# A change to a kernel

A Trainium2 kernel in Tile. Each change is traced through the code before it is run; then its result is given, and at the end why.

## The inputs

From the reference program:

~~~python
D_MODEL = 1024
BATCH = 1
SEQ = 512
DEPTH = 1
N_META = 16
CHUNK = 128
PAD = CHUNK - N_META
RET_HEADS = 4
RET_DK = D_MODEL // RET_HEADS
RET_DV = 2 * RET_DK
SB_HEADS = D_MODEL // 64
SB_DH = 64
D_FF = -(-8 * D_MODEL // (3 * 256)) * 256
ROPE_BASE = 10000.0
NORM_EPS = 1e-6
GN_EPS = 1e-5
PROJ_SPLIT = (
    RET_HEADS * RET_DK,
    RET_HEADS * RET_DK,
    RET_HEADS * RET_DV,
    RET_HEADS * RET_DV,
    SB_HEADS * SB_DH,
    SB_HEADS * SB_DH,
    SB_HEADS * SB_DH,
    D_MODEL,
    D_MODEL,
)
PROJ_WIDTH = sum(PROJ_SPLIT)
HEAD_DIM = 64
MIX_WIDTH = D_MODEL
W_A = MIX_WIDTH // 2
W_B = MIX_WIDTH - W_A
N_HEADS_A = W_A // HEAD_DIM
N_HEADS_B = W_B // HEAD_DIM
CONV_A_WIDTH = 3
CONV_B_WIDTH = 31
IN_PROJ_WIDTH = 3 * W_A + 2 * W_B
D_FF_2 = ((8 * D_MODEL // 3 + 255) // 256) * 256
RMS_EPS = 1e-6
LN_EPS = 1e-5
_drawn_inputs = setup_inputs
def setup_inputs(seed=0):
    out = dict(first_inputs(seed))
    for name, value in second_inputs(seed + 1).items():
        if name != "x":
            out[name + "_2"] = value
    return out
def setup_inputs(seed=0):
    import zlib
    import numpy as np
    out = dict(_drawn_inputs(seed))
    spreads = {}
    factors = {'norm_mix_post': 2.669,
     'norm_ffn_pre': 2.716,
     'norm_ffn_post': 12.965,
     'conv_b_bias_2': 43.416,
     'ln_b_gain_2': 155.24,
     'ln_b_bias_2': 200.0,
     'pre_mix_norm_2': 4.566,
     'post_mix_norm_2': 15.38,
     'pre_ffn_norm_2': 3.675,
     'post_ffn_norm_2': 17.784,
     'meta_tokens_2': 2.678}
    for name, (base, spread) in spreads.items():
        noise = np.random.default_rng([zlib.crc32(name.encode()), seed]).standard_normal(out[name].shape)
        drawn = base * np.exp(spread * noise) if base else spread * noise
        out[name] = __import__('jax').numpy.asarray(drawn.astype(out[name].dtype))
    for name, factor in factors.items():
        out[name] = (out[name] * factor).astype(out[name].dtype)
    return out
~~~

## The kernel

This version passes the check below. Parts that the changes do not touch are left out, as marked.

~~~python
from contextlib import ExitStack
import numpy as np
import concourse.bass as bass
import concourse.tile as tile
from concourse import mybir
from concourse.masks import make_identity
F32 = mybir.dt.float32
F32R = mybir.dt.float32r
BF16 = mybir.dt.bfloat16
AF = mybir.ActivationFunctionType
ALU = mybir.AluOpType
PSUM = bass.MemoryType.PSUM
D = 1024
T = 512
NM = 16
L = T + NM
H_R = 4
# ... lines 18 to 23 stand in the diff
    return ("B", name, r0, nk, c0, ncol)
def _feat(name, c0):
# ... lines 26 to 37 stand in the diff
        if m < 8:
            p.append(_feat("w_in", GB + 128 * m))
    for h in range(H_R):
        for base in (RQ, RK):
            for d in range(2):
                p.append(_feat("w_in", base + 256 * h + 128 * d))
        if h > 0:
            for mm in range(4):
                p.append(("R", "w_ret_out", 512 * (h - 1), mm))
        for base in (RV, RG):
            for b in range(2):
                for kk in range(2):
                    p.append(_blk("w_in", 512 * kk, 4, base + 512 * h + 256 * b, 256))
    for mm in range(4):
        p += [_feat("w_in", GA + 256 * mm), _feat("w_in", GA + 256 * mm + 128)]
        p.append(("R", "w_ret_out", 512 * (H_R - 1), mm))
    for k in range(8):
        p.append(_blk("w_out", 128 * k, 1, 0, 1024))
    for f in range(FT):
        p.append(_feat("w_ffn_in", 128 * f))
        p.append(_feat("w_ffn_in", 2816 + 128 * f))
    for hf in range(2):
        for kk in range(11):
            p.append(_blk("w_ffn_out", 256 * kk, 2, 512 * hf, 512))
    for i in range(4):
        p.append(_feat("w_in_2", 1536 + 128 * i))
        p.append(_feat("w_in_2", 2048 + 128 * i))
    for i in range(4):
        p.append(_feat("w_in_2", 512 + 128 * i))
        p.append(_feat("w_in_2", 1024 + 128 * i))
        p.append(_feat("w_in_2", 128 * i))
    for k in range(8):
        p.append(_blk("w_out_2", 128 * k, 1, 0, 1024))
    for f in range(FT):
        p.append(_feat("w_gate_2", 128 * f))
        p.append(_feat("w_up_2", 128 * f))
    for hf in range(2):
        for kk in range(11):
            p.append(_blk("w_down_2", 256 * kk, 2, 512 * hf, 512))
    return p
def pack_weights(inputs, plan):
    out = np.empty((len(plan), 128, 1024), np.float32)
    for i, s in enumerate(plan):
        w = inputs[s[1]][0]
        if s[0] == "B":
            _, _, r0, nk, c0, ncol = s
            a = w[r0:r0 + 128 * nk, c0:c0 + ncol].reshape(nk, 128, ncol).transpose(1, 0, 2)
        else:
            _, _, r0, mm = s
            a = w[r0:r0 + 512, 256 * mm:256 * mm + 256].reshape(4, 128, 2, 128).transpose(1, 2, 0, 3)
        out[i] = a.reshape(128, 1024)
    return out
def shape_constants():
    half = D // H_R // 2
    inv = np.float32(10000.0) ** (-np.arange(half, dtype=np.float32) / np.float32(half))
    ang = (np.arange(L, dtype=np.float32)[None, :] * inv.astype(np.float32)[:, None]).astype(np.float32)
    rot = np.stack([np.cos(ang.astype(np.float64)), np.sin(ang.astype(np.float64))], 1).astype(np.float32)
# ... lines 95 to 99 left out
    s = np.arange(NM)[None, :, None]
    decm = np.exp(log_g * (t + NM - s)) * scale
    mask = np.where(np.arange(128)[None, :] >= np.arange(128)[:, None], -1e30, 0.0)
    return rot, dec.astype(np.float32), decm.astype(np.float32), mask.astype(np.float32)
class Order:
    def __init__(self):
        self.now, self.n, self.tasks = 0.0, 0, []
        self.clock, self.ready = {}, {}
    def op(self, engine, cost, outs, ins):
# ... lines 109 to 115 stand in the diff
        self.now += self.left(*tiles)
    def spawn(self, gen, delay=0.0):
        t = [self.now + delay, self.n, gen, False]
        self.n += 1
        self.tasks.append(t)
        return t
    def later(self, delay, fn):
        def gen():
            fn()
            return
            yield
        return self.spawn(gen(), delay)
    def _next(self):
        return min((t for t in self.tasks), key=lambda t: (t[0], t[1]), default=None)
    def tick(self):
        while True:
            t = self._next()
            if t is None or t[0] > self.now:
                return
            self._advance(t)
    def _advance(self, t):
        try:
            d = next(t[2])
            t[0] = self.now + max(d, 1.0)
# ... lines 140 to 142 left out
    def until(self, cond):
        while not cond():
            t = self._next()
            self.now = max(self.now, t[0])
            self._advance(t)
    def done(self, t):
        self.until(lambda: t[3])
class Engine:
    def __init__(self, engine, order, name):
        self.engine, self.order, self.name = engine, order, name
    def cost(self, op, out, ins, kw):
        n = 1
# ... lines 155 to 161 stand in the diff
        if self.name == "pool":
            return 470.0 if op == "tensor_tensor" else 60.0 + 0.5 * n
        sb = [x for x in ins if x.tensor.space != PSUM]
        m = max([n] + [int(np.prod(x.shape[1:])) for x in ins])
        if op in ("tensor_copy", "tensor_scalar") and len(sb) == len(ins):
            return 70.0 + 0.52 * m
        return 70.0 + 1.04 * m + (60.0 if op == "scalar_tensor_tensor" and len(sb) == len(ins) else 0.0)
    def __getattr__(self, op):
        f = getattr(self.engine, op)
# ... lines 171 to 178 left out
class Stream:
    def __init__(self, sync, act, vec, order, raw, pool_hi, pool_lo, src, plan, load_ahead):
        self.sync, self.act, self.vec, self.order, self.raw, self.pools, self.src, self.plan = sync, act, vec, order, raw, (pool_hi, pool_lo), src, plan
        self.load_ahead = load_ahead
        self.n_raw = self.n_split = self.n_got = 0
        self.raws, self.parts, self.place = {}, {}, {}
    def load(self, upto):
        while self.n_raw < min(upto, len(self.plan)):
            t = self.raw.tile([128, 1024], F32, tag="wr", name="wr")
            self.sync.dma_start(out=t, in_=self.src[self.n_raw])
            self.raws[self.n_raw] = t
            self.n_raw += 1
    def split(self, upto, wait=True):
        while self.n_split < min(upto, len(self.plan)):
            self.load(self.n_split + 1)
            n = self.n_split
            raw = self.raws.pop(n)
            pools = self.place.get(n, self.pools)
            hi = pools[0].tile([128, 1024], F32R, tag="wh", name="wh")
            lo = pools[1].tile([128, 1024], F32R, tag="wl", name="wl")
            self.act.activation(hi, raw, AF.Copy)
            def low(hi=hi, lo=lo, raw=raw):
                self.vec.tensor_tensor(lo, raw, hi.bitcast(F32), op=ALU.subtract)
            if wait:
                low()
            self.parts[n] = (hi, lo, None if wait else self.order.later(self.order.left(hi) - 100.0, low))
            self.n_split += 1
    def ahead(self, n):
        self.split(self.n_got + n, wait=False)
    def get(self, spec, ahead=2):
        assert self.plan[self.n_got] == spec, (self.plan[self.n_got], spec)
        self.split(self.n_got + 1)
        hi, lo, t = self.parts.pop(self.n_got)
        if t and not t[3]:
            self.order.tasks.remove(t)
            next(t[2], None)
            t[3] = True
        self.split(self.n_got + 1 + ahead, wait=False)
        self.load(self.n_split + self.load_ahead)
        self.n_got += 1
        self.order.need(hi)
        return hi, lo
def body(tc, io, plan):
    nc = tc.nc
    with ExitStack() as ctx:
        pers = ctx.enter_context(tc.tile_pool(name="pers", bufs=1))
        rawp = ctx.enter_context(tc.tile_pool(name="rawp", bufs=3))
        whp = ctx.enter_context(tc.tile_pool(name="whp", bufs=4))
        wlp = ctx.enter_context(tc.tile_pool(name="wlp", bufs=4))
        gpool = ctx.enter_context(tc.tile_pool(name="gpool", bufs=2))
        stat = ctx.enter_context(tc.tile_pool(name="stat", bufs=8))
        ctx.enter_context(tc.manual_schedule())
        od = Order()
        act, vec, pool, sync = (Engine(x, od, n) for x, n in (
            (nc.scalar, "act"), (nc.vector, "vec"), (nc.gpsimd, "pool"), (nc.sync, "dma")))
        ws = Stream(sync, act, vec, od, rawp, whp, wlp, io["w"], plan, 2)
        A = slice(None)
        def cs(c0, n):
# ... lines 237 to 243 stand in the diff
        def mm3(out, a, b, start, stop):
            mm(out, a[0], b[0], start, False)
            mm(out, a[0], b[1], False, False)
# ... lines 247 to 252 stand in the diff
        def split(hi, lo, src):
            act.activation(hi, src, AF.Copy)
            vec.tensor_tensor(lo, src, hi.bitcast(F32), op=ALU.subtract)
        def load_g(i):
            g = gpool.tile([128, 1024], F32, tag="g", name="g")
            sync.dma_start(out=g, in_=io["g"][i])
            return g
        def small(tag, n=1):
            return stat.tile([128, n], F32, tag=tag, name=tag)
        def rstd_var(v, P=128):
            r = small("rstd")
            pool.tensor_tensor(r[:P], v, mhalf[:P], op=ALU.pow)
            return r[:P]
        def rstd(ssq, n, eps, P=128):
            v = small("var")
            vec.tensor_scalar(v[:P], ssq, 1.0 / n, eps, op0=ALU.mult, op1=ALU.add)
            return rstd_var(v[:P], P)
        def add_ss(a, b, P=128):
            s = small("ssum")
            vec.tensor_tensor(s[:P], a, b, op=ALU.add)
            return s[:P]
        def to_hT(hn, P, col0, pspool, tag, extra=None):
            for hf in range(2):
                ps = pspool.tile([128, 512], F32, tag=tag, name="ps_t")
                v = ps.rearrange("p (k t) -> p k t", k=4)[:, :, 0:P]
                for k in range(4):
                    transpose(v[:, k, :], hn[:P, cs(512 * hf + 128 * k, 128)])
                ks = cs(4 * hf, 4)
                hi, lo = hT_hi[:, ks, cs(col0, P)], hT_lo[:, ks, cs(col0, P)]
                split(hi, lo, v)
# ... lines 283 to 290 stand in the diff
                act.activation(hn[:P, cs(512 * hf, 512)], x[:, cs(512 * hf, 512)], AF.Square, accum_out=s[:P])
                ss.append(s[:P])
            r = rstd(add_ss(ss[0], ss[1], P), 1024, 1e-6, P)
            yield od.left(r) - 300.0
            for hf in range(2):
                c = cs(512 * hf, 512)
                vec.scalar_tensor_tensor(hn[:P, c], x[:, c], r, g[:P, c], op0=ALU.mult, op1=ALU.mult)
            yield od.left(hn) - 600.0
            to_hT(hn, P, col0, pspool, tag, extra)
# ... lines 300 to 304 left out
        def finish(c, first, src, t, g, dst, then):
# ... lines 306 to 309 left out
            yield od.left(r) - 300.0
            for i, p in enumerate((first[0], t)):
                d = dst[:, cs(512 * i, 512)]
                vec.scalar_tensor_tensor(d, p, r, d, op0=ALU.mult, op1=ALU.add)
            yield from then(c)
        def featT(w, outs, act, nk=8):
            wv = [x.rearrange("p (k c) -> p k c", c=128) for x in w]
            for ps, c0, n in outs:
                for k in range(nk):
                    od.tick()
                    mm3(ps, pr(wv, A, k, A), pr(act, A, k, cs(c0, n)), k == 0, k == nk - 1)
        def xfeat(spec, P, act=None, act0=NM):
            w = ws.get(spec)
            ps = P.tile([128, 512], F32, tag="mm", name="ps_x")
            featT(w, [(ps, act0, T)], act or hT)
            return ps
        def lfeat(spec, P):
            w = ws.get(spec)
            ps = [P.tile([128, 512], F32, tag="mm", name="ps_l") for _ in range(2)]
            featT(w, [(ps[0][:, 0:HALF], 0, HALF), (ps[1][:, 0:HALF], HALF, HALF)], hT)
            return [x[:, 0:HALF] for x in ps]
        def zeroed(tp, shape, n):
            ts = [tp.tile(shape, F32R, name="st%d" % i, tag="st%d_%d" % (i, shape[1])) for i in range(n)]
            for t in ts:
                pool.memset(t.bitcast(F32), 0.0)
            return ts
        def stack(t, hi2, lo, src):
# ... lines 337 to 356 stand in the diff
                    wk = pr(w[k // 4], A, k % 4, A)
                    if k:
                        mm(ps[0:16, 0:256], mst[:, k, 0:16], wk[1], False, False)
                    mm(ps[0:48, 0:256], mst[:, k, :], wk[0], k == 0, k == 7)
                    if not k:
                        mm(ps[0:16, 0:256], mst[:, k, 0:16], wk[1], False, False)
                ma = mwork.tile([16, 256], F32, tag="ma", name="ma")
                act.activation(ma, ps[32:48, 0:256], AF.Copy)
                mb = mwork.tile([16, 256], F32, tag="mb", name="mb")
                vec.tensor_tensor(mb, ma, ps[0:16, 0:256], op=ALU.add)
                emit_m(mb)
        mixer1 = ExitStack()
        mwork = mixer1.enter_context(tc.tile_pool(name="mwork", bufs=1))
        mst = mixer1.enter_context(tc.tile_pool(name="mstp", bufs=1)).tile([128, 8, 48], F32R, name="mst")
# ... lines 371 to 380 stand in the diff
        ident = pers.tile([128, 128], F32, name="ident")
        make_identity(nc, ident)
        mhalf = pers.tile([128, 1], F32, name="mhalf")
        pool.memset(mhalf, -0.5)
        pool.memset(mst.bitcast(F32), 0.0)
        hT_hi = pers.tile([128, 8, L], F32R, name="hT_hi")
        hT_lo = pers.tile([128, 8, L], F32R, name="hT_lo")
        hT = (hT_hi, hT_lo)
        ysb_stack = ExitStack()
        ysb, sgb, sgp = [], {}, []
        def open_ysb():
            p = ysb_stack.enter_context(tc.tile_pool(name="ysbp", bufs=1, side="right"))
            ysb.extend([p.tile([128, 8, 512], F32R, name="ysb_hi"), p.tile([128, 8, 512], F32R, name="ysb_lo")])
            sgp.append(ysb_stack.enter_context(tc.tile_pool(name="sgp", bufs=4, side="right")))
        def gate_b(m, pool):
            ps = xfeat(_feat("w_in", GB + 128 * m), pool)
            sgb[m] = sgp[0].tile([128, 512], F32, tag="sgb", name="sgb")
# ... lines 398 to 424 stand in the diff
                rows = cs(64 * hh, 64)
                W = NM + 128 * (i + 1)
                be = S.tile([128, L], F32, tag="be", name="be", bufs=4)
                om = S.tile([128, L + 2], F32, tag="om", name="om", bufs=2)
                for a0, a1 in ([(0, W)] if W <= 512 else [(HALF, L), (0, HALF)]):
                    z = PZ.tile([128, 512], F32, tag="z", name="z")
                    zz = z[:, 0:a1 - a0]
                    mm(zz, q[hh][:, cs(128 * i, 128)], k[hh][:, a0:a1], True, False)
                    if a1 == W:
                        mm(z[:, W - 128 - a0:W - a0], identb, maskb, False, False)
                    mm(zz, q[hh][rows, cs(128 * i, 128)], klo[rows, a0:a1], False, True)
# ... lines 436 to 442 left out
            def stage_b(hd, i, be):
                if i == 0:
                    st["aT"] = [S.tile([128, 1920], F32R, tag=n, name=n) for n in ("aT_hi", "aT_lo")]
                    st["tm"] = P.tile([128, 512], F32, tag="tm", name="tm")
                aT, tm = st["aT"], st["tm"]
                tr = P.tile([128, 512], F32, tag="tr", name="tr")
                for j in range(i + 1):
                    transpose(tr[:, cs(128 * j, 128)], be[:, cs(NM + 128 * j, 128)])
                transpose(tm[0:16, cs(128 * i, 128)], be[:, 0:NM])
                n = i + 1
                d = [x[:, 128 * i:128 * i + 384 * n].rearrange("p (j c) -> p j c", c=384)[:, :, 0:128] for x in aT]
                split(d[0], d[1], tr[:, 0:128 * n].rearrange("p (j c) -> p j c", c=128))
                if i == 3:
                    stack(aMs[hd % 2], 32, 64, tm[0:16, :])
# ... lines 457 to 472 stand in the diff
                y2 = st["y2"]
                act.activation(y2[rows], av[64:128], AF.Copy)
                vec.tensor_tensor(y2[rows], y2[rows], av[0:64], op=ALU.add)
                if hh == 1:
                    split(ysb[0][:, p], ysb[1][:, p], y2)
                st["heads"] = hd + 1
            def stick(spacing):
                units = [(hd, i) for hd in range(16) for i in range(4)]
                na, nb, started, bes = 0, 0, -1e9, {}
                free = {"z": 0.0, "tr": 0.0, "av": 0.0}
                heads = []
                while st["heads"] < 16:
                    if heads and od.left(*heads[0][1:]) == 0.0 and free["av"] <= od.now:
                        hd, aT = heads[0][0], heads.pop(0)[1:3]
                        stage_c(hd, aT)
                        free["av"] = od.clock["vec"] + 100.0
                    elif nb < na and od.left(bes[nb]) == 0.0 and free["tr"] <= od.now and len(heads) < 2:
# ... lines 490 to 492 left out
                        if i == 3:
                            heads.append((hd, st["aT"][0], st["aT"][1], aMs[hd % 2]))
                        nb += 1
                    elif (na < len(units) and na - nb < 4 and units[na][0] // 2 in qkv and started + spacing <= od.now
                          and free["z"] <= od.now):
                        started = od.now
                        bes[na] = stage_a(*units[na])
                        free["z"] = od.clock["act"] + 100.0
                        na += 1
                    yield 150.0
            maskf = SC.tile([128, 128], F32, name="maskf")
            sync.dma_start(out=maskf, in_=io["mask"])
            maskb = SC.tile([128, 128], BF16, name="maskb")
            vec.tensor_copy(maskb, maskf)
# ... lines 507 to 524 stand in the diff
                    act.activation(q[n][a], ps[a], AF.Copy)
                    vec.tensor_tensor(q[n][b], ps[a], q[n][a].bitcast(F32), op=ALU.subtract)
                k = [S.tile([128, L], F32R, tag="sk%d" % n, name="sk") for n in range(2)]
                klo = S.tile([128, L], F32R, tag="sklo", name="sklo")
                for i, ps in enumerate(lfeat(_feat("w_in", SK + 128 * p), P2)):
                    for n in range(2):
                        a, b, c = cs(64 * n, 64), cs(64 - 64 * n, 64), cs(HALF * i, HALF)
                        act.activation(k[n][a, c], ps[a], AF.Copy)
# ... lines 533 to 540 stand in the diff
        macc = mixer1.enter_context(tc.tile_pool(name="macc", bufs=1))
        msb = macc.tile([128, 8, 512], F32, name="msb")
        with tc.tile_pool(name="BP", bufs=4, space=PSUM) as BP:
            for m in range(8):
                ps = xfeat(_feat("w_sb_out", 128 * m), BP, act=ysb, act0=0)
                vec.tensor_tensor(msb[:, m], sgb.pop(m), ps, op=ALU.mult)
                if m < 4:
# ... lines 548 to 557 left out
        rot = R.tile([128, 2, L], F32, name="rot")
        sync.dma_start(out=rot, in_=io["rot"])
        cos, sin = rot[:, 0], rot[:, 1]
        rvm, sM = zeroed(R, [80, 512], 2)
        off = [0, 512, 896, 1152]
        def rotate(ps1, ps2, dst, c0, s0, n):
# ... lines 564 to 569 left out
            act.activation(dst[0][:, 0, cs(s0, n)], ts[0], AF.Copy)
            vec.tensor_tensor(ts[2], ts[2], ts[3], op=ALU.add)
            act.activation(dst[0][:, 1, cs(s0, n)], ts[2], AF.Copy)
# ... lines 573 to 575 left out
        def scores(q, k, sT, dec, decm):
            for j in (0, 1, 2, 3, -1):
                t0, r = max(j, 0) * 128, (16 if j < 0 else 128)
                k0 = 0 if j < 0 else NM + 128 * j
                n = T - t0
                ps = R2.tile([128, 512], F32, tag="s", name="ps_s")
                for d in range(2):
                    mm3(ps[0:r, 0:n], pr(k, A, d, cs(k0, r)), pr(q, A, d, slice(t0, T)), d == 0, d == 1)
                tA = R.tile([128, 512], F32, tag="tA", name="ts", bufs=6)
                vec.tensor_tensor(tA[0:r, 0:n], ps[0:r, 0:n], (decm if j < 0 else dec)[0:r, 0:n], op=ALU.mult)
                if j < 0:
                    stack(sM, 32, 64, tA[0:16])
                else:
                    split(sT[0][:, cs(off[j], n)], sT[1][:, cs(off[j], n)], tA[:, 0:n])
                yield max(2500.0, od.left(ps))
        def outputs(sT, v, y):
            for i in range(4):
                ps = R2.tile([128, 512], F32, tag="y", name="ps_y", bufs=2)
                for j in range(i + 1):
                    mm3(ps, pr(sT, A, cs(off[j] + 128 * (i - j), 128)), pr(v, A, j, A), j == 0, False)
                mm(ps, sM[:, cs(128 * i, 128)], rvm, False, True)
# ... lines 597 to 601 left out
                yield od.left(r)
                vec.tensor_scalar(y[:, i], ps, mv[:, 0:1], r, op0=ALU.subtract, op1=ALU.mult)
                yield 300.0
        def turn(y):
            for c in range(4):
# ... lines 607 to 609 left out
                split(yT[0][:, :, cs(128 * c, 128)], yT[1][:, :, cs(128 * c, 128)],
                      ps.rearrange("p (e t) -> p e t", e=4))
                yield max(1500.0, od.left(yT[1]))
        def ret_out(h, mm_, then):
            w = [x.rearrange("p (m k c) -> p m k c", m=2, k=4) for x in ws.get(("R", "w_ret_out", 512 * h, mm_))]
            for m2 in range(2):
                ps = RP.tile([128, 512], F32, tag="mm", name="ps_r")
                for e in range(4):
                    od.tick()
                    mm3(ps, pr(w, A, m2, e, A), pr(yT, A, e, A), e == 0, e == 3)
                then(2 * mm_ + m2, ps)
        def ret_first(m, ps):
            act.activation(ret[:, m], ps, AF.Copy)
# ... lines 623 to 625 left out
        for h in range(H_R):
            dec = R.tile([128, T], F32, tag="dec", name="dec")
            sync.dma_start(out=dec, in_=io["dec"][h])
            decm = R.tile([16, T], F32, tag="decm", name="decm")
            sync.dma_start(out=decm, in_=io["decm"][h])
            q = [R.tile([128, 2, T], F32R, tag="qk", name="rq", bufs=4) for _ in range(2)]
            k = [R.tile([128, 2, L], F32R, tag="qk", name="rk", bufs=4) for _ in range(2)]
            ps1 = xfeat(_feat("w_in", RQ + 256 * h), RP)
            ps2 = xfeat(_feat("w_in", RQ + 256 * h + 128), RP)
            rotate(ps1, ps2, q, NM, 0, T)
            ps1 = lfeat(_feat("w_in", RK + 256 * h), RP)
            ps2 = lfeat(_feat("w_in", RK + 256 * h + 128), RP)
            for i in range(2):
                rotate(ps1[i], ps2[i], k, HALF * i, HALF * i, HALF)
            if h > 0:
                od.done(turned)
# ... lines 642 to 645 left out
            scored = od.spawn(scores(q, k, sT, dec, decm), od.left(k[1]))
            for b in range(2):
                bs = cs(256 * b, 256)
                nat_block(RV + 512 * h + 256 * b,
                          lambda c, ps: split(v[0][:, c, bs], v[1][:, c, bs], ps),
                          lambda m: stack(rvm[:, bs], 64, 32, m), RP)
            od.done(scored)
            y = R.tile([128, 4, 512], F32, tag="y", name="y")
            made = od.spawn(outputs(sT, v, y), od.left(sT[1], sM, v[1]))
# ... lines 655 to 665 left out
            for b in range(2):
                bs = cs(256 * b, 256)
                nat_block(RG + 512 * h + 256 * b, emit_g, None, RP)
                if b == 0:
                    od.done(made)
                    for f in gates:
                        f()
            turned = od.spawn(turn(y), od.left(y))
        def gate_a(m):
            ps = xfeat(_feat("w_in", GA + 128 * m), RP)
# ... lines 676 to 678 left out
        od.done(turned)
# ... lines 680 to 686 left out
        for c in range(4):
            sync.dma_start(out=h_res[:, c], in_=io["x"][128 * c:128 * c + 128])
        def ret_last(m, ps):
# ... lines 690 to 693 left out
            split(mT[0][:, m], mT[1][:, m], t)
# ... lines 695 to 702 left out
        P = ctx.enter_context(tc.tile_pool(name="P", bufs=6, space=PSUM))
# ... lines 704 to 706 left out
        def settle():
            while late:
                od.done(late.pop(0))
            while closers:
                closers.pop(0)()
        def run_tiles(tiles, first, between={}):
            def prep(n):
                spec, wide, post = tiles[n]
                w = ws.get(spec, min(2, 3 - n) if n < first else 2)
                if wide:
                    ps = [P.tile([128, 512], F32, tag="mm", name="ps")[:, 0:HALF] for _ in range(2)]
                    return w, ps, [(ps[0], 0, HALF), (ps[1], HALF, HALF)]
                ps = P.tile([128, 512], F32, tag="mm", name="ps")
                return w, ps, [(ps[:, 0:256], NM, 256), (ps[:, 256:512], NM + 256, 256)]
            while len(late) > 2:
                od.done(late.pop(0))
# ... lines 723 to 727 left out
            for n in range(first):
                featT(st[n][0], st[n][2][1:2], hT)
                tiles[n][2](st[n][1])
                ws.ahead(min(n + 1, 2))
            for n in range(first, len(tiles)):
# ... lines 733 to 735 left out
                if not tiles[n][1]:
                    outs = [(ps, NM, T)]
                featT(w, outs, hT)
                tiles[n][2](ps)
        def norm_next(g):
            def then(c):
                yield from pre_norm(h_res[:, c], 128, g, NM + 128 * c, NW, PT)
            return then
        def out_proj(name, act, gi_post, gi_pre, first, ready=None, before=None):
            gpost, gpre = load_g(gi_post), load_g(gi_pre)
            kept = 4 if ready else ws.n_split - ws.n_got
            with tc.tile_pool(name="OW", bufs=8 - kept) as OW:
                for k in range(kept, 8):
                    ws.place[ws.n_got + k] = (OW, OW)
                w, ps, pn, done = [], {}, {}, {}
                k1 = 4 if ready else 8
                def open_ps(c):
                    for hf in range(2):
                        ps[c, hf] = P.tile([128, 512], F32, tag="mm", name="ps_o")
                def step(c, hf, k):
                    od.tick()
                    mm3(ps[c, hf], pr(act, A, k, cs(128 * c, 128)), pr(w[k], A, cs(512 * hf, 512)), k == 0, k == 7)
                def close(c, hf):
                    if hf == 0:
                        pn[c] = NW.tile([128, 1024], F32, tag="pn", name="pn")
                        done[c] = half(ps[c, 0], gpost, pn[c][:, 0:512])
                    else:
                        late.append(od.spawn(finish(c, done[c], ps[c, 1], pn[c][:, 512:1024], gpost, h_res[:, c],
# ... lines 764 to 767 left out
                for k in range(k1):
                    w.append(ws.get(_blk(name, 128 * k, 1, 0, 1024), 1))
                    if before:
                        before(k)
                    for c in range(first):
                        step(c, 0, k), step(c, 1, k)
                for k in range(k1, 8):
                    w.append(ws.get(_blk(name, 128 * k, 1, 0, 1024), 4 - kept if k == 7 else 1))
                for c in range(4):
                    if ready:
                        ready(c)
# ... lines 779 to 782 left out
                    elif c >= first:
                        open_ps(c)
                    for hf in range(2):
                        for k in range(0 if c >= first and not ready else k1, 8):
                            step(c, hf, k)
                        close(c, hf)
                    if ready and c == 2:
                        ws.ahead(2)
# ... lines 791 to 797 stand in the diff
                if "fi" not in hold:
                    hold["fi"] = fi.enter_context(tc.tile_pool(name="FI", bufs=4, side="right"))
                return hold["fi"].tile([128, 512], F32, tag="ff", name="ff")
            def on_a(f):
                def post(ps):
                    sa = ftile()
                    act.activation(sa, ps, AF.Silu)
                    hold[f] = sa
                return post
            def on_b(f):
                def post(ps):
                    gt = ftile()
                    vec.tensor_tensor(gt, hold.pop(f), ps, op=ALU.mult)
                    act.activation(gT[0][:, f], gt, AF.Copy)
                    od.later(1300.0, lambda: vec.tensor_tensor(gT[1][:, f], gt, gT[0][:, f].bitcast(F32), op=ALU.subtract))
                return post
            tiles = []
            for f in range(FT):
# ... lines 816 to 819 left out
            then = then()
            f0 = []
            for hf in range(2):
                ps = [P.tile([128, 512], F32, tag="mm", name="ps_o") for _ in range(4)]
                end = 11 - (tail if hf else 0)
                def step(c, kk, w):
                    for k2 in range(2):
                        od.tick()
                        k = 2 * kk + k2
                        mm3(ps[c], pr(gT, A, k, cs(128 * c, 128)), pr(w, A, cs(512 * k2, 512)), k == 0, k == 21)
                for kk in range(end):
                    w = ws.get(_blk(names[2], 256 * kk, 2, 512 * hf, 512), 2 if kk < end - 1 else 1)
                    for c in range(4):
                        step(c, kk, w)
                w = [ws.get(_blk(names[2], 256 * kk, 2, 512 * hf, 512), 1) for kk in range(end, 11)]
                for c in range(4):
                    for kk in range(end, 11):
                        step(c, kk, w[kk - end])
                    if hf == 0:
                        f0.append(half(ps[c], gpost, ftile()))
                    else:
                        pn = NW.tile([128, 1024], F32, tag="pn", name="pn")
                        late.append(od.spawn(finish(c, f0[c], ps[c], pn[:, 0:512], gpost, h_res[:, c], then)))
# ... lines 843 to 847 left out
        def to_block2():
            g = load_g(4)
            xm = NW.tile([128, 1024], F32, tag="pn", name="xm")
            sync.dma_start(out=xm[:NM], in_=io["meta2"])
            od.spawn(pre_norm(xm[:NM], NM, g, 0, NW, PT), 20000.0)
            return norm_next(g)
        ffn((lambda f: _feat("w_ffn_in", 128 * f), lambda f: _feat("w_ffn_in", 2816 + 128 * f), "w_ffn_out"), 3, to_block2)
# ... lines 855 to 860 left out
        sync.dma_start(out=cp, in_=io["cp"])
        gpad = M.tile([128, 4, 14 + L], F32, name="gpad")
# ... lines 863 to 878 left out
        def conv_chain(i):
            js = [j for j in range(31) if j not in on_pe.get(i, ())]
            chains[i] = [(lambda j=j, n=n: conv_tap(i, j, i not in on_pe and n == 0)) for n, j in enumerate(js[:-halved])]
# ... lines 882 to 884 left out
        def conv_b():
            last = None
            parts = [chains] + ends
            while conv["part"] < 3:
                while od.clock["vec"] < od.now + 800.0 and conv["part"] < 3:
                    now = parts[conv["part"]]
                    c = [i for i in now if i != last] or list(now)
# ... lines 892 to 894 left out
                    elif c:
                        i = max(c, key=lambda i: len(now[i]))
                        now[i].pop(0)()
                        last = i
                        if not now[i]:
                            del now[i]
                    else:
                        break
                    if not now and not conv["open"]:
                        conv["part"] += 1
                yield 100.0
        def diagonals():
            DG = dg.enter_context(tc.tile_pool(name="DG", bufs=1, side="right"))
            for i, js in on_pe.items():
                gh[i] = [DG.tile([128, 14 + L], F32R, name=n, tag=n + str(i)) for n in ("g_hi", "g_lo")]
                diag[i] = [DG.tile([128, len(js), 128], F32R, name=n, tag=n + str(i)) for n in ("dg_hi", "dg_lo")]
            for i, js in on_pe.items():
                wt = [DG.tile([128, 31], F32R, name=n, tag=n + str(i)) for n in ("wt_hi", "wt_lo")]
                act.activation(wt[0], cp[:, i, 3:34], AF.Copy)
                vec.tensor_tensor(wt[1], cp[:, i, 3:34], wt[0].bitcast(F32), op=ALU.subtract)
                for n, j in enumerate(js):
                    for d, w in zip(diag[i], wt):
                        act.activation(d[:, n], ident, AF.Copy, scale=w[:, j:j + 1].bitcast(F32))
                    yield 600.0
        def conv_pe(i):
            def run():
                ps = P.tile([128, 512], F32, tag="mm", name="ps_c")
# ... lines 922 to 1005 left out
        tiles = []
# ... lines 1007 to 1040 left out
def kernel(**inputs):
# ... lines 1042 to 1058 left out
    io = {k[3:]: nc.dram_tensor(k, a.shape, mybir.dt.from_np(a.dtype), kind="ExternalInput").ap() for k, a in arrays.items()}
    io["out"] = nc.dram_tensor("out_0_dram", (T, D), F32, kind="ExternalOutput").ap()
# ... lines 1061 to 1064 left out
~~~

## The check

Each version is built for the chip and then run in the instruction-level simulator with its race detector on. The run must end, and the outputs must be finite and agree with the reference within bounds. A version can fail by a data race, a semaphore race, a deadlock, NaN or inf, wrong values, a read of memory that it has not written, or a refusal by the build. The simulator fills memory that was never written with NaN and refuses most reads of bytes that still belong to an earlier tile. Tile gives a tile its slot at its first write; tiles of one tag take their slots in the order in which the code first writes them, while other ready work may be reordered; a deadlock over slots is found when the kernel is built. The race detector takes semaphore waits and drains, with what follows from them, as order. Queue order serves between TensorE's matmuls and transposes, except in the row-tile case below; on another engine it does not order a compute instruction's write after an earlier compute instruction's read, whatever the distance. It also counts as data races, when nothing orders them, two engines on one PSUM bank and 32-partition quadrant, reads included; two matmuls from different row tiles of one tiling mode into one bank and quadrant; and two Pool instructions in which different Q7 cores both read or both write the same 16 partitions, the cores being counted from each operand's start partition. A wait on an engine's compute instruction covers its earlier compute instructions. Most reads of SBUF or PSUM bytes last written under another tensor's name are refused, padding included.

## Change 1, to the kernel above

~~~diff
--- before.py
+++ after.py
@@ -18,6 +18,7 @@
 FT = 22
 HALF = L // 2
 RQ, RK, RV, RG, SQ, SK, SV, GA, GB = 0, 1024, 2048, 4096, 6144, 7168, 8192, 9216, 10240
+PARTWISE = ("hT_", "Y_", "mT_", "yT_", "ysb_", "gg_", "z_", "v_", "st0", "st1", "hn")
 G_NAMES = ["norm_mix_pre", "norm_mix_post", "norm_ffn_pre", "norm_ffn_post",
            "pre_mix_norm_2", "post_mix_norm_2", "pre_ffn_norm_2", "post_ffn_norm_2"]
 def _blk(name, r0, nk, c0, ncol):
@@ -26,12 +27,13 @@
     return _blk(name, 0, 8, c0, 128)
 def make_plan():
     p = []
-    for q in range(4):
-        for kk in range(2):
-            p.append(_blk("w_in", 512 * kk, 4, SV + 256 * q, 256))
-        for pr in (2 * q, 2 * q + 1):
-            p.append(_feat("w_in", SQ + 128 * pr))
-            p.append(_feat("w_in", SK + 128 * pr))
+    for kk in range(2):
+        p.append(_blk("w_in", 512 * kk, 4, SV, 256))
+    for pr in range(8):
+        if 1 <= pr < 7:
+            p.append(_feat("w_in", SV + 128 * (pr + 1)))
+        p.append(_feat("w_in", SQ + 128 * pr))
+        p.append(_feat("w_in", SK + 128 * pr))
     for m in range(12):
         if m >= 4:
             p.append(_feat("w_sb_out", 128 * (m - 4)))
@@ -109,7 +111,7 @@
         t = max([self.clock.get(engine, 0.0)] + [self.ready.get(x.tensor.name, 0.0) + 130.0 for x in ins]) + cost
         self.clock[engine] = t
         for x in outs:
-            self.ready[x.tensor.name] = t
+            self.ready[x.tensor.name] = t + (2200.0 if engine == "dma" else 0.0)
     def left(self, *tiles):
         return max(0.0, max(self.ready.get(x.tensor.name, 0.0) for x in tiles) + 100.0 - self.now)
     def need(self, *tiles):
@@ -155,7 +157,7 @@
         for d in out.shape[1:]:
             n *= d
         if self.name == "dma":
-            return 500.0 + n * out.shape[0] * 4 / 380.0
+            return n * out.shape[0] * 4 / 380.0
         if self.name == "act":
             extra = sum(100.0 for k in ("accum_out", "scale", "bias") if hasattr(kw.get(k), "tensor"))
             return 60.0 + 0.9 * n + extra
@@ -237,7 +239,12 @@
             return slice(c0, c0 + n)
         def pr(x, *idx):
             return (x[0][idx], x[1][idx])
+        def stall(*xs):
+            for x in xs:
+                if not x.tensor.name.startswith(PARTWISE):
+                    od.now = max(od.now, od.ready.get(x.tensor.name, 0.0) + 100.0)
         def mm(out, a, b, start, stop):
+            stall(a, b)
             nc.tensor.matmul(out, lhsT=a, rhs=b, start=start, stop=stop)
             od.now += max(107.0, out.shape[-1] / 2.38)
             od.ready[out.tensor.name] = od.now
@@ -247,6 +254,7 @@
             mm(out, a[1], b[0], False, stop)
         def transpose(out, x):
             p = x.shape[0]
+            stall(x)
             nc.tensor.transpose(out, x, ident[:p, :p])
             od.now += 107.0
             od.ready[out.tensor.name] = od.now
@@ -283,8 +291,8 @@
                 if extra is not None:
                     vec.tensor_copy(extra[:, ks, 0:P], hi.bitcast(F32))
                     vec.tensor_copy(extra[:, ks, 32:32 + P], lo.bitcast(F32))
-        def pre_norm(x, P, g, col0, work, pspool, tag="t", extra=None):
-            hn = work.tile([128, 1024], F32, tag="hn", name="hn", bufs=2)
+        def pre_norm(x, P, g, col0, work, pspool, tag="t", extra=None, bufs=2):
+            hn = work.tile([128, 1024], F32, tag="hn", name="hn", bufs=bufs)
             ss = []
             for hf in range(2):
                 s = small("ssq%d" % hf)
@@ -337,20 +345,22 @@
             act.activation(t[0:16], src, AF.Copy)
             act.activation(t[hi2:hi2 + 16], src, AF.Copy)
             vec.tensor_tensor(t[lo:lo + 16], src, t[0:16].bitcast(F32), op=ALU.subtract)
-        def nat_block(base, emit_x, emit_m, P, then=None):
+        def nat_block(base, emit_x, emit_m, P, before=None, ahead=2):
             w = []
             for kk in range(2):
-                c = ws.get(_blk("w_in", 512 * kk, 4, base, 256))
+                c = ws.get(_blk("w_in", 512 * kk, 4, base, 256), ahead)
                 w.append([x.rearrange("p (k c) -> p k c", c=256) for x in c])
             for c in range(4):
+                if before:
+                    before(c)
                 ps = P.tile([128, 512], F32, tag="mm", name="ps_n")
                 for k in range(8):
                     od.tick()
                     mm3(ps[:, 0:256], pr(hT, A, k, cs(NM + 128 * c, 128)), pr(w[k // 4], A, k % 4, A), k == 0, k == 7)
-                if then:
-                    then(c)
                 emit_x(c, ps[:, 0:256])
             if emit_m is not None:
+                if before:
+                    before(4)
                 ps = P.tile([128, 512], F32, tag="mm", name="ps_m")
                 for k in range(8):
                     od.tick()
@@ -371,10 +381,12 @@
         front = ExitStack()
         F = front.enter_context(tc.tile_pool(name="F", bufs=1, side="right"))
         x0 = [F.tile([128, 1024], F32, tag="xin%d" % c, name="xin") for c in range(5)]
-        sync.dma_start(out=x0[0], in_=io["x"][0:128])
+        for hf in range(2):
+            sync.dma_start(out=x0[0][:, cs(512 * hf, 512)], in_=io["x"][0:128, cs(512 * hf, 512)])
         g = load_g(0)
+        ws.load(1)
+        sync.dma_start(out=x0[1], in_=io["x"][128:256])
         ws.load(2)
-        sync.dma_start(out=x0[1], in_=io["x"][128:256])
         sync.dma_start(out=x0[2], in_=io["x"][256:384])
         sync.dma_start(out=x0[3], in_=io["x"][384:512])
         sync.dma_start(out=x0[4][:NM], in_=io["meta"])
@@ -398,27 +410,25 @@
             act.activation(sgb[m], ps, AF.Sigmoid)
         with tc.tile_pool(name="S", bufs=2) as S, tc.tile_pool(name="SC", bufs=1) as SC, \
                 tc.tile_pool(name="SP", bufs=1, space=PSUM) as P, tc.tile_pool(name="SZ", bufs=2, space=PSUM) as PZ, tc.tile_pool(name="SP2", bufs=3, space=PSUM) as P2:
-            vms, aMs = zeroed(SC, [80, 256], 2), zeroed(SC, [80, 512], 2)
+            vms, aMs = zeroed(SC, [80, 128], 4), zeroed(SC, [80, 512], 2)
             qkv, st = {}, {"heads": 0}
-            norms = []
+            norms, there = [], {}
+            def first_norm(c):
+                P_ = 128 if c < 4 else NM
+                yield from pre_norm(x0[c][:P_], P_, g, NM + 128 * c if c < 4 else 0, F, PZ, "z", extra=mst if c == 4 else None, bufs=5)
+                there[c] = od.ready[hT_lo.tensor.name] + 100.0
             for c in range(5):
-                P_ = 128 if c < 4 else NM
-                norms.append(pre_norm(x0[c][:P_], P_, g, NM + 128 * c if c < 4 else 0, F, PZ, "z", extra=mst if c == 4 else None))
-            def rest(n):
-                for _ in norms[n]:
-                    pass
+                norms.append(od.spawn(first_norm(c), od.left(x0[c])))
+            for n in range(2):
+                od.later(od.left(ws.raws[n]), lambda n=n: ws.split(n + 1, False))
             def first_norms(c):
-                rest(c + 1)
-                if c < 3:
-                    next(norms[c + 2])
-                else:
+                od.done(norms[c])
+                od.now = max(od.now, there[c])
+                if c == 4:
                     front.close()
                     open_ysb()
-            next(norms[0])
-            ws.split(1)
-            rest(0)
-            ws.split(2)
-            next(norms[1])
+                    ws.ahead(2)
+            od.until(lambda: ws.n_split == 2)
             def stage_a(hd, i):
                 p, hh = hd // 2, hd % 2
                 q, k, klo, _, _ = qkv[p]
@@ -457,16 +467,15 @@
             def stage_c(hd, aT):
                 p, hh = hd // 2, hd % 2
                 _, _, _, v, vm = qkv[p]
-                vh = 2 * (p % 2) + hh
                 rows = cs(64 * hh, 64)
                 av = P.tile([128, 512], F32, tag="av", name="av")
                 def high(j):
-                    mm(av[:, 128 * j:], v[:, j, vh].rearrange("p a e -> p (a e)"), aT[0][:, 512 * j:384 * j + 512],
+                    mm(av[:, 128 * j:], v[:, j, hh].rearrange("p a e -> p (a e)"), aT[0][:, 512 * j:384 * j + 512],
                        j == 0, j == 3)
                 def low(j):
-                    mm(av[0:64, 128 * j:], v[:, j, vh, 0], aT[1][:, 512 * j:384 * j + 512], False, False)
+                    mm(av[0:64, 128 * j:], v[:, j, hh, 0], aT[1][:, 512 * j:384 * j + 512], False, False)
                 high(0), low(0), high(1), low(1), high(2), low(2), low(3)
-                mm(av[0:64], vm[:, cs(64 * vh, 64)], aMs[hh], False, False)
+                mm(av[0:64], vm[:, cs(64 * hh, 64)], aMs[hh], False, False)
                 high(3)
                 if hh == 0:
                     st["y2"] = S.tile([128, T], F32, tag="y2", name="y2", bufs=1)
@@ -507,18 +516,40 @@
             identb = SC.tile([128, 128], BF16, name="identb")
             vec.tensor_copy(identb, ident)
             stick_task = od.spawn(stick(2100.0))
-            v = vm = None
+            vs = {}
+            def v_tile(p):
+                vs[p] = S.tile([128, 4, 2, 2, 64], F32R, tag="v", name="v", bufs=3), vms[p % 4]
+                return vs[p]
+            def turn_v(p, vT):
+                v, vm = v_tile(p)
+                ps = P2.tile([128, 512], F32, tag="mm", name="ps_v")
+                for j in range(4):
+                    transpose(ps[:, cs(128 * j, 128)], vT[:, cs(NM + 128 * j, 128)])
+                split(v[:, :, :, 0, :], v[:, :, :, 1, :], ps.rearrange("p (j h e) -> p j h e", j=4, h=2))
+                ps = P2.tile([128, 512], F32, tag="mm", name="ps_v")
+                transpose(ps[0:NM, 0:128], vT[:, 0:NM])
+                stack(vm, 64, 32, ps[0:NM, 0:128])
             for p in range(8):
                 if p >= 2:
                     od.until(lambda: st["heads"] >= 2 * (p - 1))
-                if p % 2 == 0:
-                    v = S.tile([128, 4, 4, 2, 64], F32R, tag="v", name="v")
-                    vm = vms[p // 2 % 2]
-                    def emit_x(c, ps, v=v):
-                        s = ps.rearrange("p (h e) -> p h e", h=4)
-                        split(v[:, c, :, 0, :], v[:, c, :, 1, :], s)
-                    nat_block(SV + 128 * p, emit_x, lambda m: stack(vm, 64, 32, m), P2, None if p else first_norms)
+                if p == 0:
+                    v_tile(0), v_tile(1)
+                    def emit_x(c, ps):
+                        for n in range(2):
+                            s = ps[:, cs(128 * n, 128)].rearrange("p (h e) -> p h e", h=2)
+                            split(vs[n][0][:, c, :, 0, :], vs[n][0][:, c, :, 1, :], s)
+                    def emit_m(m):
+                        for n in range(2):
+                            stack(vs[n][1], 64, 32, m[:, cs(128 * n, 128)])
+                    nat_block(SV, emit_x, emit_m, P2, first_norms, 0)
+                elif p < 7:
+                    vT = S.tile([128, L], F32, tag="vT", name="vT", bufs=1)
+                    for i, ps in enumerate(lfeat(_feat("w_in", SV + 128 * (p + 1)), P2)):
+                        act.activation(vT[:, cs(HALF * i, HALF)], ps, AF.Copy)
+                    turning = od.later(od.left(vT), lambda p=p, vT=vT: turn_v(p + 1, vT))
                 ps = xfeat(_feat("w_in", SQ + 128 * p), P2)
+                if 1 <= p < 7:
+                    od.done(turning)
                 q = [S.tile([128, T], F32R, tag="sq%d" % n, name="sq") for n in range(2)]
                 for n in range(2):
                     a, b = cs(64 * n, 64), cs(64 - 64 * n, 64)
@@ -533,8 +564,7 @@
                         vec.tensor_tensor(klo[a, c], ps[a], k[n][a, c].bitcast(F32), op=ALU.subtract)
                 for n in range(2):
                     vec.tensor_copy(k[n][cs(64 - 64 * n, 64)], k[n][cs(64 * n, 64)].bitcast(F32))
-                od.later(od.left(q[0], q[1], k[0], k[1], klo, v, vm),
-                         lambda p=p, x=(q, k, klo, v, vm): qkv.__setitem__(p, x))
+                od.later(od.left(q[0], q[1], k[0], k[1], klo), lambda p=p, x=(q, k, klo) + vs[p]: qkv.__setitem__(p, x))
             for m in range(4):
                 gate_b(m, P2)
             od.done(stick_task)
@@ -791,7 +821,7 @@
         def ffn(names, gi_post, then, tail=3):
             G = ExitStack()
             gp = G.enter_context(tc.tile_pool(name="G", bufs=1))
-            gT = (gp.tile([128, FT, 512], F32R, name="g_hi"), gp.tile([128, FT, 512], F32R, name="g_lo"))
+            gT = (gp.tile([128, FT, 512], F32R, name="gg_hi"), gp.tile([128, FT, 512], F32R, name="gg_lo"))
             fi = ExitStack()
             hold = {}
             def ftile():
~~~

### Trace

**Step 1. Hunks in order.**
- `PARTWISE`: a tuple of name prefixes for the order model.
- `make_plan`: the SV/SQ/SK part of the weight list is reordered.
- `Order.op` and `Engine.cost`: DMA timing estimates only.
- `stall` in `mm` and `transpose`: moves `od.now`, emits nothing.
- `pre_norm`: `bufs` for tag `hn`, now 5 in pool F.
- `nat_block`: `then` becomes `before`, plus `ahead`; `before(4)` precedes the meta matmuls.
- First loads: `x0[0]` in two DMAs, `ws.load` reordered.
- `vms`: four [80,128] tiles; the norms become tasks; the first weight splits are delayed.
- `stage_c`: index `hh` replaces `vh`.
- Pair loop: `v` has 3 slots of [128,4,2,2,64]; `vT` and `turn_v` are added; P2 tag `mm` gets new users.
- `qkv` takes `vs[p]`; `gT` is renamed `gg_*`.

**Step 2. Does the plan match the gets?** The plan holds two SV blocks (256 columns), SQ0, SK0; then for pr=1 SV+256, SQ1, SK1; for pr=6 SV+896, SQ6, SK6; for pr=7 SQ7, SK7. The loop at p=0 calls `nat_block(SV…)`, SQ, SK. At p=1 it calls `lfeat` on SV+128·2=256, then SQ, SK; at p=6 on SV+896; at p=7 only SQ and SK. Equal, so the assert in `get` holds. GB follows as before. `pack_weights` follows the plan.

**Step 3. Shapes and values of v.** `lfeat` returns two [128,264] banks, and both are copied into `vT` [128,528], so every byte is written. `transpose(ps[:, 128j…], vT[:, NM+128j…])` gives tokens by features, 4·128=512 columns, one bank. The view `(j h e)` is 4·2·64. `v[:, :, :, 0, :]` is [128,4,2,64]: three free dimensions, and j (step 256) and h (step 128) even form one run of step 128. `v[:, j, hh]` is [128,2,64], flattened to 128 columns for `high`. Pair p owns columns SV+128p, head `hh` at 64·hh, as `vh` selected before. For p=0, `emit_x` fills pairs 0 and 1 from halves of 256 columns. Correct.

The meta part: `transpose(ps[0:NM, 0:128], vT[:, 0:NM])` gives 16 by 128; `stack(vm, 64, 32, …)` puts hi at 0 and 64, lo at 32. `aMs` has hi at 0 and 32, lo at 64, so the products are hi·hi, lo·hi, hi·lo. The padding rows come from the memsets in `zeroed`. All these memsets start at partition 0, so each Q7 core keeps its own partitions.

**Step 4. Can a v or vm be overwritten early?** `v_tile(0)` and `v_tile(1)` come at p=0, v2 at p=1 takes the third slot. At p=2, v3 needs v0's slot; `od.until(heads >= 2)` has emitted pair 0's `stage_c`. In general v(p+1) needs pair p−2, and `heads >= 2*(p-1)` covers pairs 0 to p−2; at p=6, v7 needs pair 4 and heads is at least 10. `vms[(p+1)%4]` was last read by pair p−3, earlier still. `vs[p]` for p≥2 exists because `od.done(turning)` ran in iteration p−1. `vT` has one slot, and that same `od.done` emits its transposes before the next copy.

**Step 5. P2 with three slots.** At p=1 the order is l0, l1, x, then two `ps_v`. `turn_v` may fire in `featT`'s `od.tick()` or only at `od.done(turning)`, while `ps_x` is still unread. The copies of l0 and l1 to `vT` are already emitted, so their two slots serve the two `ps_v`. If it fires before `ps_x`'s first matmul, slots are given at first write, and the two `ps_v` are each drained within the same task. No cycle. Banks stay 3+2+3=8.

Could ACT and VectorE meet on the `ps_v` bank in `stack`? The second ACT read and the vector read share a bank and quadrant; Tile serializes same-bank pairs of two engines within a tensor.

**Step 6. The norm tasks.** Five `first_norm` tasks interleave at their yields. `hn` has 5 slots and each stat tag 8, against at most 5 live. `to_hT` has no yield, so its z tiles come in turn. `mst`, `ident`, `mhalf` and both hT tiles are created before. Chunk c's matmuls follow `od.done(norms[c])`, so hT columns NM+128c are written in code first. The meta matmuls and `mst` follow `before(4)`, and so do SQ and SK. `front.close()` also comes only at c=4, after all five norms.

**Step 7. Space.** F grows from 5·4+2·4=28 KiB to 40 KiB on the right side. After closing, `ysbp` (2·16 KiB) and `sgp` (4·2 KiB) take 40 KiB there while S and SC are still open. The peak does not grow. In S, v falls from 16 to 12 KiB and `vT` adds about 2.1 KiB; `vms` remains 2 KiB.

**Step 8. Weight slots at the start.** `od.until(n_split == 2)` has the two `later` splits among its tasks, and nothing else splits there. `get` 0 with `ahead=0` loads raws 2 and 3; raw 3 takes raw 0's slot, already read. `get` 1 forces low(1). `ws.ahead(2)` at `before(4)` splits 2 and 3 into the remaining wh slots. `get` 2 splits 4, whose hi takes block 0's slot after all its matmuls. It also loads raw 6 into raw 3's slot; is low(3) perhaps not yet written in code? low(3) needs only raw 3, hi 3 and the fourth wl slot, none of which depends on raw 6's DMA. low(3) is on VectorE and the DMA on `sync`, so low(3) can go and the DMA waits for it; no cycle.

**Step 9. Can the changed clock lose a write?** Reads behind tasks are guarded by `od.done(scored)`, `od.done(made)`, `od.done(turned)`, or forced in `get`. In the FFN the low part of `gT` is a 1300 ns task; column 21 is read at kk=10, many ticks later. `qkv` no longer waits for v's estimate, but v's writes are emitted before `__setitem__`, and Tile's semaphores order the reads. Convolution lines and parts of the late tail are left out; nothing is concluded from them.

**Step 10. Weighing.** No fault was met. The riskiest new access is `turn_v` reusing v's third-back slot and two P2 banks amid `xfeat`; `od.until(lambda: st["heads"] >= 2 * (p - 1))` and `od.done(turning)` close it. What remains is a reordering by the changed clock in lines not printed. The forecast is a pass.

Verdict before the run: it passes the check (chance of passing: 87 in 100).

### Result

The version passed the check.

## Why change 1 passed

A near version deadlocked:

~~~text
DeadlockException: Deadlock detected!
Tile wr_462 (needed by I-463, InstDMACopy from kernel.py::179) is waiting for a slot of tag 'wr' (without tag= or offset=, a tile's tag is its name) of pool 'rawp' (bufs=3); all of that tag's slots are held by wr_192, wr_194, wr_457.
Tile hn_237 (needed by I-239, InstActivation from kernel.py::179) is waiting for a slot of tag 'hn' (without tag= or offset=, a tile's tag is its name) of pool 'F' (bufs=2); all of that tag's slots are held by hn_198, hn_223.
If the tiles on a line above must be live at the same time, raise bufs= for their tag or give some of them another tag.
  line 1091, in kernel: with tile.TileContext(nc) as tc:
~~~

From that version to this one:

~~~diff
--- before.py
+++ after.py
@@ -292,6 +292,6 @@
                     vec.tensor_copy(extra[:, ks, 0:P], hi.bitcast(F32))
                     vec.tensor_copy(extra[:, ks, 32:32 + P], lo.bitcast(F32))
-        def pre_norm(x, P, g, col0, work, pspool, tag="t", extra=None):
-            hn = work.tile([128, 1024], F32, tag="hn", name="hn", bufs=2)
+        def pre_norm(x, P, g, col0, work, pspool, tag="t", extra=None, bufs=2):
+            hn = work.tile([128, 1024], F32, tag="hn", name="hn", bufs=bufs)
             ss = []
             for hf in range(2):
@@ -416,5 +416,5 @@
             def first_norm(c):
                 P_ = 128 if c < 4 else NM
-                yield from pre_norm(x0[c][:P_], P_, g, NM + 128 * c if c < 4 else 0, F, PZ, "z", extra=mst if c == 4 else None)
+                yield from pre_norm(x0[c][:P_], P_, g, NM + 128 * c if c < 4 else 0, F, PZ, "z", extra=mst if c == 4 else None, bufs=5)
                 there[c] = od.ready[hT_lo.tensor.name] + 100.0
             for c in range(5):
~~~

The weakest place is the first normalisation. The kernel before the change started chunk c+2 only after `rest(c + 1)`, so the code had only one `hn` open at a time and `bufs=2` was enough. Now `norms.append(od.spawn(first_norm(c), od.left(x0[c])))` makes five independent tasks. `pre_norm` first writes `hn` in its Square and yields twice before `to_hT` reads it, so up to five can be open at once. `bufs=5` gives each its own slot, whatever the interleaving.

The near version differs only in keeping two. Its message shows this: `hn_237`, needed by the activation I-239, waits while `hn_198` and `hn_223` hold both slots. The likely cycle runs through ScalarE. `tc.manual_schedule()` makes it issue its instructions in the order in which the kernel wrote them, so the Square I-239 probably stands in front of ScalarE work, such as a `split` copy, that must be done before an earlier `hn` can be released; it is not a Square of the earlier chunks, since both Squares of a chunk are written before its first yield. The message does not name that link. The `wr_462` line is likely a consequence: the activations that read raw weights are behind the same Square. The slot rule comes from the message and the checker's description, the depth of five from the code.

On a chip. No chip run of this version is shown, and a pass in the simulator leaves that open.

The trace in hindsight. The forecast was right. Step 6 decided the case with "`hn` has 5 slots and each stat tag 8, against at most 5 live": recounted, five tasks each open one `hn`. It did not say that two slots would fail, and step 10 ranked `turn_v` as the riskiest access, while the near run points to `hn`. Step 8's raw slots recount correctly; its "low(3) can go and the DMA waits for it" leaned on the two being on different engines, and the pass settles that no cycle over slots arose. Step 9 left the convolution lines open; the pass settles those too for the simulator.

To carry over. When code that ran in a fixed sequence becomes tasks that interleave at yields, count how many tiles of each tag can be written but not yet have had their last use at once, and compare that with `bufs`.
